# A change to a kernel

A Trainium2 kernel in Tile. Each change is traced through the code before it is run; then its result is given, and at the end why.

## The inputs

From the reference program:

~~~python
D_MODEL = 1024
BATCH = 1
SEQ = 256
DEPTH = 2
GRID_W = 64
CTX_LEN = 256
EPS = 1e-6
ROPE_BASE = 10000.0
ATTN_BLOCK = 128
A_HEADS = 4
A_DK = 128
A_DV = 128
A_WIDTH = A_HEADS * A_DK
HGRN_CHUNK = 16
B_HEADS = 4
B_HALF = 64
B_DV = 2 * B_HALF
B_WIDTH = B_HEADS * B_DV
EVEN_IN = 5 * A_WIDTH + 3 * B_WIDTH
C_HEADS = 16
C_KV_HEADS = 4
C_HEAD_DIM = 64
C_WINDOW = 128
ODD_IN = (C_HEADS + 2 * C_KV_HEADS) * C_HEAD_DIM
N_EXPERTS = 16
N_GROUPS = 4
EXPERTS_PER_GROUP = N_EXPERTS // N_GROUPS
TOP_K = 2
D_EXPERT = 1024
MOE_BLOCK = 128
N_EVEN = (DEPTH + 1) // 2
N_ODD = DEPTH // 2
F32 = jnp.float32
HEAD_DIM = 64
ATT_HEADS = D_MODEL // HEAD_DIM
ATT_WIDTH = ATT_HEADS * HEAD_DIM
ROT_DIM = HEAD_DIM // 4
ROPE_THETA = 500000.0
DILATED_PATTERNS = ((128, 1), (512, 4), (2048, 16))
MAX_REACH = 2048
Q_BLOCK = 128
SSM_WIDTH = D_MODEL // 2
SSM_GROUP = 16
SSM_GROUPS = SSM_WIDTH // SSM_GROUP
SSM_STATE = 64
POOL_WIDTH = 2 * D_MODEL
POOL_WINDOWS = (2, 4, 8, 16)
RMS_EPS = 1e-6
def setup_inputs(seed=0):
    out = dict(first_inputs(seed))
    for name, value in second_inputs(seed + 1).items():
        if name != "x":
            out[name + "_2"] = value
    return out
def setup_inputs(seed=0):
    import zlib
    import numpy as np
    out = dict(_drawn_inputs(seed))
    spreads = {}
    factors = {'hgrn_lb_logits': 8.0,
     'hgrn_onorm_g': 3.212,
     'swa_sink': 8.0,
     'ssm_a_re_2': 200.0,
     'ssm_glu_b_2': 8.0,
     'ssm_a_im_2': 33.768,
     'ssm_log_dt_2': 39.192,
     'ssm_b_re_2': 46.664,
     'ssm_b_im_2': 46.32,
     'ssm_c_re_2': 47.344,
     'ssm_c_im_2': 46.896}
    for name, (base, spread) in spreads.items():
        noise = np.random.default_rng([zlib.crc32(name.encode()), seed]).standard_normal(out[name].shape)
        drawn = base * np.exp(spread * noise) if base else spread * noise
        out[name] = __import__('jax').numpy.asarray(drawn.astype(out[name].dtype))
    for name, factor in factors.items():
        out[name] = (out[name] * factor).astype(out[name].dtype)
    return out
~~~

## The kernel

This version passes the check below. Parts that the changes do not touch are left out, as marked.

~~~python
import math
from contextlib import ExitStack
import numpy as np
import concourse.bass as bass
import concourse.tile as tile
from concourse import mybir
from concourse._compat import with_exitstack
from concourse.bass import ds
F32 = mybir.dt.float32
F32R = mybir.dt.float32r
BF16 = mybir.dt.bfloat16
I32 = mybir.dt.int32
# ... lines 13 to 16 left out
P = 128
D = 1024
NE = 16
# ... lines 20 to 36 left out
    same = (i[:, None] // CH) == (i[None, :] // CH)
# ... lines 38 to 76 left out
class Kern:
    NW = 14
    def __init__(self, ctx, tc, a, out, dbg=None):
# ... lines 80 to 82 left out
        self.R = ctx.enter_context(tc.tile_pool(name="R", bufs=1))
        self.W = ctx.enter_context(tc.tile_pool(name="W", bufs=self.NW))
        self.hl = ctx.enter_context(tc.tile_pool(name="hl", bufs=3))
# ... lines 86 to 95 left out
        at = 0
# ... lines 97 to 102 left out
        on = C.tile([P, P], BF16, name="ones_b")
# ... lines 104 to 141 left out
    def split(self, v, perm=False):
        nc = self.nc
        k, c = v.shape[1], v.shape[2]
        h = self.hl.tile([P, 1024], F32R, name="wh", tag="wh")[:, :k * c].rearrange("p (k c) -> p k c", k=k)
        l = self.hl.tile([P, 1024], F32R, name="wl", tag="wl")[:, :k * c].rearrange("p (k c) -> p k c", k=k)
# ... lines 147 to 158 left out
    def rows(self, W, K, c0, cn=512, perm=False):
# ... lines 160 to 175 left out
    def feat(self, outs, W, K, c0, x, xs, cn=512, perm=False, chk=False):
# ... lines 177 to 181 left out
    def tokm(self, outs, W, K, c0, x, ts, cn=512, chk=False):
# ... lines 183 to 187 left out
    def rsqrt(self, v, shape):
# ... lines 189 to 194 left out
        for _ in range(3):
# ... lines 196 to 263 left out
        W = self.a["ada_w"][layer]
# ... lines 265 to 302 left out
    def mod_row(self, layer, r, v, tag, bufs=2, pool=None):
# ... lines 304 to 329 left out
    def router_prep(self, layer, NT):
# ... lines 331 to 349 left out
        self.XG = [self.W.tile([P, 2, D], F32, name="xg", tag="w") for _ in range(nr)]
        self.rss = self.C.tile([P, NT, 2], F32, name="rss", tag="rss", bufs=1)
        self.NT = NT
# ... lines 353 to 372 left out
        nc, ps, wk, NT = self.nc, self.ps, self.wk, self.NT
# ... lines 374 to 391 left out
    def layer0(self):
        nc, tc, a = self.nc, self.tc, self.a
        with ExitStack() as st:
# ... lines 395 to 398 left out
            hu = [[self.unit("hT%s%d" % (s, i), F32R) for i in range(2)] for s in "hl"]
# ... lines 400 to 408 left out
            for _ in self.ada_group(0, 0):
# ... lines 410 to 431 left out
            def acc2(tag):
                return [ps.tile([P, 512], F32, name="mm", tag=tag, bufs=4 if tag == "up" else 2) for _ in range(2)]
# ... lines 434 to 446 left out
            Y = [self.R.tile([P, D], F32, name="Y", tag="big", bufs=5) for _ in range(4)]
# ... lines 448 to 638 left out
        on = wk.tile([P, P], F32, name="ong", bufs=1)
# ... lines 640 to 703 left out
    def route(self, NT, CB):
# ... lines 705 to 812 left out
        R=dict(idx=idx,wts=wts,cnt=cnt,mxi=mxi,ex=ex,pl=pl,inn=inn,tokf=tokf,wrow=wrow,oh=oh_)
# ... lines 814 to 824 left out
    def ffn(self, layer, NT, CB, rs, after, side=None):
        nc, tc, a = self.nc, self.tc, self.a
        wg, wu, wd = a["moe_w_gate"][layer], a["moe_w_up"][layer], a["moe_w_down"][layer]
        with ExitStack() as st:
# ... lines 829 to 855 left out
            R = self.route(NT, CB)
# ... lines 857 to 874 left out
            over = lambda: self.overflow(NT, CB, wg, wu, wd, h2d, R, self.K, add1)
            if big:
                self.run_moe(NT, wg, wu, wd, h2d, yd, R, add, add_ps, over, after)
            else:
                self.run_small(NT, wg, wu, wd, R, add_ps, over, after, side)
# ... lines 880 to 883 left out
            xh, xl = u[:, 0], u[:, 1]
            xg = w.tile([P, D], F32, name="xg", tag="yg", bufs=self.ygb)
            nc.gpsimd.indirect_dma_start(out=xg[:], out_offset=None, in_=h2d[:, :], in_offset=bass.IndirectOffsetOnAxis(ap=idx[:, e:e + 1], axis=0))
            for q in range(2):
                tp = ps.tile([P, 4, P], F32, name="tp", tag="tp", bufs=self.tpb)
                for c in range(4):
                    nc.tensor.transpose(tp[:, c, :], xg[:, (q * 4 + c) * P:(q * 4 + c + 1) * P], ident)
                self.split_evac(xh[:, q * 4:q * 4 + 4, :], xl[:, q * 4:q * 4 + 4, :], tp)
            return (xh, xl)
        xT = w.tile([P, 8, CB], F32, name="xT", tag="xT", bufs=2)
        xg = w.tile([P, 512], F32, name="xg", tag="yg", bufs=self.ygb)
        nc.gpsimd.indirect_dma_start(out=xg[:], out_offset=None, in_=h2d.rearrange("t (h c) -> (t h) c", h=2), in_offset=bass.IndirectOffsetOnAxis(ap=idx[:, e:e + 1], axis=0))
        tp = ps.tile([P, 4, P], F32, name="tp", tag="tp", bufs=self.tpb)
        for c in range(4):
            nc.tensor.transpose(tp[:, c, :], xg[:, c * P:(c + 1) * P], ident)
        nc.vector.tensor_copy(xT.rearrange("p (h c) s -> p c h s", h=2), tp.rearrange("p c (h s) -> p c h s", h=2))
        return xT
    def mm(self, CB, out, x, load):
        nc = self.nc
        for k0 in range(0, 8, 2):
            v = load(k0)
            for k in range(k0, k0 + 2):
                if CB == 128:
                    h, l = self.split(v[:, k - k0:k - k0 + 1])
                    for f in range(2):
                        cs = slice(f * 512, (f + 1) * 512)
                        self.mm3(out[:, f], x[0][:, k], x[1][:, k], h[:, 0, cs], l[:, 0, cs], k == 0, k == 7)
                else:
                    for f in range(2):
                        nc.tensor.matmul(out[f * 64:f * 64 + 64, :], x[:, k, :], v[:, k - k0, f * 512:(f + 1) * 512], start=(k == 0), stop=(k == 7))
    def gu(self, CB, xT, lg, lu):
        nc, w, ps = self.nc, self.wk, self.ps
        shp = [P, 2, 512] if CB == 128 else [P, 512]
        nb = 1
        G = ps.tile(shp, F32, name="G", tag="G", bufs=nb)
        self.mm(CB, G, xT, lg)
        s = w.tile(shp, F32, name="s", tag="s", bufs=1 if CB == 128 else 2)
        U = ps.tile(shp, F32, name="U", tag="U", bufs=nb)
        if CB == 128:
            for h in range(2):
                self.last_a = nc.scalar.activation(s[:, h], G[:, h], AF.Silu).ins
            self.mm(CB, U, xT, lu)
            for h in range(2):
                self.last_v = nc.vector.tensor_tensor(s[:, h], s[:, h], U[:, h], op=OP.mult).ins
        else:
            nc.scalar.activation(s, G, AF.Silu)
            self.mm(CB, U, xT, lu)
            self.last_v = nc.vector.tensor_tensor(s, s, U, op=OP.mult).ins
        return s
    def down(self, CB, s, ld, store, slot):
        nc, w, ps, ident = self.nc, self.wk, self.ps, self.ident
        if CB == 128:
            u = self.hu[slot % 2]
            hT = (u[:, 0], u[:, 1])
            for q in range(2):
                tp = ps.tile([P, 4, P], F32, name="tp", tag="tp", bufs=self.tpb)
                for c in range(4):
                    nc.tensor.transpose(tp[:, c, :], s[:, q, c * P:(c + 1) * P], ident)
                self.split_evac(hT[0][:, q * 4:q * 4 + 4, :], hT[1][:, q * 4:q * 4 + 4, :], tp)
        else:
            hT = w.tile([P, 8, CB], F32, name="hTe", tag="hTe", bufs=2)
            tp = ps.tile([P, 4, P], F32, name="tp", tag="tp", bufs=self.tpb)
            for c in range(4):
                nc.tensor.transpose(tp[:, c, :], s[:, c * P:(c + 1) * P], ident)
            nc.vector.tensor_copy(hT.rearrange("p (h c) s -> p c h s", h=2), tp.rearrange("p c (h s) -> p c h s", h=2))
        shp = [P, 2, 512] if CB == 128 else [P, 512]
        Y = ps.tile(shp, F32, name="Y", tag="Y", bufs=1)
        self.mm(CB, Y, hT, ld)
        if store is None:
            return Y
        y = w.tile(shp, F32, name="y", tag="yg", bufs=self.ygb)
        if CB == 128:
            nc.vector.tensor_copy(y[:, 0], Y[:, 0])
            nc.scalar.copy(y[:, 1], Y[:, 1])
        else:
            nc.vector.tensor_copy(y, Y)
        store(y)
    def run_moe(self, NT, wg, wu, wd, h2d, yd, R, add, add_ps, over, after):
        nc, tc, w, ps, CB = self.nc, self.tc, self.wk, self.ps, P
        ld = lambda W: (lambda k: self.wload(W, k, 2, 0, D))
# ... lines 964 to 971 stand in the diff
            if e == NE - 1:
                with tc.issue_after(self.last_a):
                    for t, y in zip(order, got):
                        for r in range(2):
                            nc.scalar.mul(y[:, r], y[:, r], R["ws"][:, r, t:t + 1])
                        add(t, y)
            if e + 1 < NE:
# ... lines 979 to 996 stand in the diff
                nc.tensor.matmul(o[:, c], ohT[:, t], yh[c], start=True, stop=False)
                nc.tensor.matmul(o[:, c], ohT[:, t], yl[c], start=False, stop=True)
            for c in range(2):
                add_ps(t, c, o[:, c])
    def run_small(self, NT, wg, wu, wd, R, add_ps, over, after, side=None):
        nc, w, ps, CB = self.nc, self.wk, self.ps, 64
        ld = lambda W: (lambda k: self.wload(W, k, 2, 0, D))
        acc = [[ps.tile([P, 512], F32, name="acc", tag="acc", bufs=2 * NT) for _ in range(2)] for _ in range(NT)]
        tokt = w.tile([P, NT, NE], F32, name="tokt", tag="tokt", bufs=1)
        for t in range(NT):
            nc.vector.tensor_scalar(tokt[:, t], R["tokf"], -float(P * t), None, op0=OP.add)
        def rows(e):
            tp = ps.tile([P, 8, CB], F32, name="xp", tag="tp", bufs=self.tpb)
            for k in range(8):
                for i in range(3):
                    for t in range(NT):
                        nc.tensor.matmul(tp[:, k, :], self.hb[t][i][:, k * P:(k + 1) * P], R["oh"][:, t, e, :CB],
                                         start=(i == 0 and t == 0), stop=(i == 2 and t == NT - 1))
            xT = w.tile([P, 8, CB], F32, name="xT", tag="xT", bufs=2)
            self.last_v = nc.vector.tensor_copy(xT, tp).ins
            return xT
        def sums(e, Y):
            ohT = w.tile([P, NT, P], F32R, name="ohT", tag="ohT", bufs=2)
            for t in range(NT):
                nc.vector.tensor_scalar(ohT[:, t], self.K["iota"], tokt[:, t, e:e + 1], None, op0=OP.is_equal)
            yh = w.tile([P, 512], F32R, name="yh", tag="yh", bufs=2)
            yl = w.tile([P, 512], F32R, name="yl", tag="yl", bufs=2)
            wr = R["wrow"][:, e:e + 1]
            nc.scalar.mul(yh, Y, wr)
            nc.vector.scalar_tensor_tensor(yl, Y, wr, yh.bitcast(F32), op0=OP.mult, op1=OP.subtract)
            def f():
                for y in (yh, yl):
                    for t in range(NT):
                        for c in range(2):
                            r = slice(64 * c, 64 * c + 64)
                            nc.tensor.matmul(acc[t][c], ohT[r, t], y[r], start=(e == 0 and y is yh), stop=(e == NE - 1 and y is yl))
            return f
# ... lines 1034 to 1041 stand in the diff
                while self.side_step(side):
                    pass
            s = self.gu(CB, xT, ld(wg[e]), ld(wu[e]))
            if pend:
                pend()
            for _ in range(2):
                if side and 0 < e < NE - 1:
                    self.side_step(side)
# ... lines 1050 to 1055 stand in the diff
            for c in range(2):
                add_ps(t, c, acc[t][c])
    def side_step(self, side):
        with self.tc.issue_after(self.last_v):
            return next(side, True) is None
    def overflow(self, NT, CB, wg, wu, wd, h2d, R, consts, add):
        nc,w,tc=self.nc,self.wk,self.tc
        CO=NT*P-CB; nb=CO//CB
        mreg=nc.values_load(R['mxi'][:1,0:1],min_val=0,max_val=NT*P)
        with tc.If(mreg>CB):
            tabo=tc.dram_tile([NE*CO,1],I32,name="tabo%d"%CB); ydo=tc.dram_tile([NE*CO,D],F32,name="ydo%d"%CB)
            z=w.tile([P,D],F32,name="zo",tag="yg",bufs=self.ygb)
            nc.vector.memset(z,0.0)
            for i in range(NE*CO//P): nc.sync.dma_start(ydo[i*P:(i+1)*P,:],z)
            zi=w.tile([P,NE*CO//P],I32,name="zi",tag="zi",bufs=1)
            nc.vector.memset(zi,0)
            nc.sync.dma_start(tabo.rearrange("(p c) one -> p (c one)",p=P),zi)
            tok=w.tile([P,4],I32,name="tok",tag="tok",bufs=1)
            nc.gpsimd.iota(tok,pattern=[[P,4]],base=0,channel_multiplier=1)
            o=w.tile([P,2,NT],F32,name="dof",tag="dof",bufs=1)
            nc.vector.scalar_tensor_tensor(o,R['ex'],float(CO),R['pl'],op0=OP.mult,op1=OP.add)
            nc.vector.scalar_tensor_tensor(o,R['inn'],float(BIG),o,op0=OP.mult,op1=OP.add)
            do=w.tile([P,2,NT],I32,name="do",tag="do",bufs=1)
            nc.vector.tensor_scalar(do,o,-float(CB),None,op0=OP.add)
            for r in range(2):
                for t in range(NT):
                    nc.gpsimd.indirect_dma_start(out=tabo[:,:],out_offset=bass.IndirectOffsetOnAxis(ap=do[:,r,t:t+1],axis=0),
                        in_=tok[:,t:t+1],in_offset=None,bounds_check=NE*CO-1,oob_is_err=False)
            self.ou=[self.unit("ou%d"%i) for i in range(4)]
            with tc.For_i(0,NE) as e:
                creg=nc.values_load(R['cnt'][:1,ds(e,1)],min_val=0,max_val=NT*P)
                with tc.For_i(0,nb) as b:
                    with tc.If(creg>(b+1)*CB):
                        self.block(CB,CO,e,b,wg,wu,wd,h2d,ydo,tabo,consts)
            for t in range(NT):
                f=None
                for r in range(2):
                    y=w.tile([P,D],F32,name="yg",tag="yg",bufs=self.ygb)
                    nc.vector.memset(y,0.0)
                    nc.gpsimd.indirect_dma_start(out=y[:],out_offset=None,in_=ydo[:,:],in_offset=bass.IndirectOffsetOnAxis(ap=do[:,r,t:t+1],axis=0),bounds_check=NE*CO-1,oob_is_err=False)
                    if r==0:
                        f=y
                        nc.vector.tensor_scalar(f,y,R['wts'][:,r,t:t+1],None,op0=OP.mult)
                    else:
                        nc.vector.scalar_tensor_tensor(f,y,R['wts'][:,r,t:t+1],f,op0=OP.mult,op1=OP.add)
                add(t,f)
    def block(self, CB, CO, e, b, wg, wu, wd, h2d, yd, tab, consts):
        nc, w = self.nc, self.wk
        ix = w.tile([P, 1], I32, name="ixo", tag="ixo", bufs=1)
        r0 = e * CO + b * CB
        if CB == 128:
            nc.gpsimd.dma_start(ix, tab[ds(r0, CB), :])
        else:
            nc.gpsimd.dma_start(ix[:64], tab[ds(r0, 64), :])
            nc.gpsimd.dma_start(ix[64:], tab[ds(r0, 64), :])
            nc.vector.tensor_scalar(ix, ix, 2.0, self.K['half'], op0=OP.mult, op1=OP.add)
        def ld(W):
            V = W.rearrange("e (k p) c -> e p k c", p=P)
            def f(k):
                v = self.ou[k // 2].rearrange("p (k c) -> p k c", k=2)
                nc.sync.dma_start(v, V[ds(e, 1), :, k:k + 2, :].rearrange("e p k c -> p (e k) c"))
                return v
            return f
        xT = self.gather(CB, h2d, ix, 0, 0)
        s = self.gu(CB, xT, ld(wg), ld(wu))
        def st(y):
            if CB == 128:
                nc.gpsimd.dma_start(yd[ds(r0, CB), :], y.rearrange("p h c -> p (h c)"))
            else:
                for h in range(2):
                    nc.gpsimd.dma_start(yd[ds(r0, 64), h * 512:(h + 1) * 512], y[h * 64:h * 64 + 64, :])
        self.down(CB, s, ld(wd), st, 0)
    def fetch(self, t, R, yd):
        u = self.W.tile([P, 2, D], F32, name="yg", tag="w")
        for r in range(2):
            self.nc.gpsimd.indirect_dma_start(out=u[:, r], out_offset=None, in_=yd[:, :],
                                              in_offset=bass.IndirectOffsetOnAxis(ap=R["dest"][:, r, t:t + 1], axis=0))
        return u
    def units1(self):
        v4 = lambda t: t.rearrange("p (k c) -> p k c", k=8)
# ... lines 1136 to 1139 left out
    def layer1(self):
        nc, tc, a = self.nc, self.tc, self.a
        with ExitStack() as st:
# ... lines 1143 to 1160 left out
            up = [ps.tile([P, 512], F32, name="mm", tag="up", bufs=4) for _ in range(4)]
# ... lines 1162 to 1177 left out
            def queries(s):
                b = [ps.tile([P, 2, 256], F32, name="qb", tag="mm", bufs=2) for _ in range(2)]
# ... lines 1180 to 1187 left out
            def attend(s, t):
                pT = [self.W.tile([P, 4, 4, P], F32, name="pT", tag="w") for _ in range(2)]
# ... lines 1190 to 1236 left out
            for c in range(2):
                cs = slice(c * 512, (c + 1) * 512)
                o = [ps.tile([P, 512], F32, name="mm", tag="up", bufs=4) for _ in range(2)]
# ... lines 1240 to 1294 left out
    def sincos_small(self, b, n):
        nc, wk = self.nc, self.wk
        tt = self.hl.tile([P, 1024], F32, name="sct", tag="wh")
# ... lines 1298 to 1324 left out
    def ssm_prep(self):
# ... lines 1326 to 1334 left out
        hl = lambda nm, tag: self.hl.tile([P, 1024], F32, name=nm, tag=tag)
        t0 = hl("pr0", "wh")
# ... lines 1337 to 1346 left out
        are, aim, ldt = (wk.tile([P, 16], F32, name="sp%d" % c, bufs=1) for c in range(3))
# ... lines 1348 to 1352 left out
        V.tensor_tensor(ar, are, dt, op=OP.mult)
# ... lines 1354 to 1366 left out
        V.tensor_tensor(den, are, are, op=OP.mult)
# ... lines 1368 to 1371 left out
        V.tensor_tensor(cr, nr, are, op=OP.mult)
# ... lines 1373 to 1375 left out
        V.tensor_tensor(ci, ni, are, op=OP.mult)
# ... lines 1377 to 1380 left out
        tb = hl("pr1", "wl")
        tx = hl("pr2", "wl")
# ... lines 1383 to 1404 left out
        for c, nm in enumerate(("ssm_c_re_2", "ssm_c_im_2")):
            tc_ = hl("pr3", "wl")
# ... lines 1407 to 1425 left out
        for k in range(8):
            n = 2 ** k
            for q in range(4):
# ... lines 1429 to 1433 left out
                et = hl("pr4", "wl").rearrange("p (c j t) -> p c j t", c=2, j=4)
# ... lines 1435 to 1473 left out
    def proj2(self, x, W, K, c0, tag, bufs):
        b = [self.ps.tile([P, 2, 256], F32, name="pj", tag=tag, bufs=bufs) for _ in range(2)]
# ... lines 1476 to 1484 left out
    def even2(self):
        nc, tc, a = self.nc, self.tc, self.a
        with ExitStack() as st:
# ... lines 1488 to 1510 left out
            for s in range(2):
# ... lines 1512 to 1517 left out
                o = [ps.tile([P, 512], F32, name="pv", tag="pj", bufs=4) for _ in range(2)]
# ... lines 1519 to 1526 left out
            o = [ps.tile([P, 512], F32, name="yo", tag="pj", bufs=4) for _ in range(4)]
# ... lines 1528 to 1629 left out
    def odd2(self):
        nc, tc, a = self.nc, self.tc, self.a
        with ExitStack() as st:
# ... lines 1633 to 1667 left out
            def outputs(g, mh, gt):
# ... lines 1669 to 1674 left out
                if g == 0:
                    o = [ps.tile([P, 512], F32, name="yo", tag="yo", bufs=4) for _ in range(4)]
# ... lines 1677 to 1716 left out
~~~

## The check

Each version is built for the chip and then run in the instruction-level simulator with its race detector on. The run must end, and the outputs must be finite and agree with the reference within bounds. A version can fail by a data race, a semaphore race, a deadlock, NaN or inf, wrong values, a read of memory that it has not written, or a refusal by the build. The simulator fills memory that was never written with NaN and refuses most reads of bytes that still belong to an earlier tile. Tile gives a tile its slot at its first write; tiles of one tag take their slots in the order in which the code first writes them, while other ready work may be reordered; a deadlock over slots is found when the kernel is built.

## Change 1, to the kernel above

~~~diff
--- before.py
+++ after.py
@@ -964,8 +964,6 @@
         order = list(range(2, NT)) + [0, 1]
         xT = self.gather(CB, h2d, R["idx"], 0, 0)
         for e in range(NE):
-            if e == NE // 2:
-                over()
             if e == NE - 1:
                 got = [self.fetch(t, R, yd) for t in order]
             s = self.gu(CB, xT, ld(wg[e]), ld(wu[e]))
@@ -979,18 +977,20 @@
                 xT = self.gather(CB, h2d, R["idx"], e + 1, e + 1)
                 self.down(CB, s, ld(wd[e]), lambda y: nc.gpsimd.dma_start(yd[e * CB:e * CB + CB, :], y.rearrange("p h c -> p (h c)")), e)
         Y = self.down(CB, s, ld(wd[e]), None, e)
-        after()
         last = slice(NE - 1, NE)
-        ohT = w.tile([P, NT, P], F32R, name="ohT", tag="s", bufs=1)
+        u = self.W.tile([P, 2048], F32R, name="ohT", tag="w")
+        ohT = u[:, :NT * P].rearrange("p (t c) -> p t c", t=NT)
         for t in range(NT):
             f = w.tile([P, 1], F32, name="tokt", tag="tokt", bufs=2)
             nc.vector.tensor_scalar(f, R["tokf"][:, last], -float(P * t), None, op0=OP.add)
             nc.vector.tensor_scalar(ohT[:, t], self.K["iota"], f, None, op0=OP.is_equal)
-        yh = [self.hl.tile([P, 1024], F32R, name="yh", tag="wh")[:, :512] for _ in range(2)]
-        yl = [self.hl.tile([P, 1024], F32R, name="yl", tag="wl")[:, :512] for _ in range(2)]
+        yu = self.W.tile([P, 4, 512], F32R, name="yhl", tag="w")
+        yh, yl = [yu[:, c] for c in range(2)], [yu[:, 2 + c] for c in range(2)]
         for c in range(2):
             nc.scalar.mul(yh[c], Y[:, c], R["wrow"][:, last])
             nc.vector.scalar_tensor_tensor(yl[c], Y[:, c], R["wrow"][:, last], yh[c].bitcast(F32), op0=OP.mult, op1=OP.subtract)
+        over()
+        after()
         for i, t in enumerate(order):
             o = ps.tile([P, 2, 512], F32, name="yo", tag="GUYG"[i], bufs=1)
             for c in range(2):
@@ -1034,8 +1034,6 @@
         xT = rows(0)
         pend = None
         for e in range(NE):
-            if e == NE // 2:
-                over()
             if e == NE - 2:
                 self.gains2()
             if side and e == NE - 1:
@@ -1050,6 +1048,7 @@
             if e + 1 < NE:
                 xT = rows(e + 1)
             pend = sums(e, self.down(CB, s, ld(wd[e]), None, e))
+        over()
         after()
         pend()
         for t in range(NT):
~~~

### Trace

1. The diff, hunk by hunk.
- Hunk 1 (`run_moe`): `over()` leaves the expert loop at `e == 8`.
- Hunk 2 (`run_moe`): `after()` moves down. `ohT` moves from tag "s" of `wk` to a unit of pool `W` (tag "w", 14 slots). `yh`, `yl` move from `hl` (tags "wh", "wl") to one `W` unit `yu`. `over()` and `after()` now stand between the writes of `yh`/`yl` and the final matmuls.
- Hunk 3 (`run_small`): `over()` leaves the loop at `e == 8`.
- Hunk 4 (`run_small`): `over()` is called after the loop, before `after()` and `pend()`.

2. Shapes of the new tiles. `u` is [128, 2048] F32R, 8 KiB per partition. `yu` is [128, 4, 512], also 8 KiB. Both equal the existing "w" tile `[P, 2, D]` F32, so the slot size stays. The tags "GUYG" admit at most four entries in `order`, and `tok` is [P, 4], so NT is at most 4. `u[:, :NT * P]` covers columns 0 to 511. `yh` is `yu[:, 0]`, `yu[:, 1]`; `yl` is `yu[:, 2]`, `yu[:, 3]`. These four ranges are disjoint.

3. Who writes before the reads? `tensor_scalar(ohT[:, t], ...)` writes each t from 0 to NT-1, and the matmuls read only `ohT[:, t]`. Columns 512 to 2047 of `u` are never read. `nc.scalar.mul(yh[c], ...)` writes `yh[c]`, and `scalar_tensor_tensor(yl[c], ...)` reads it with one PSUM input, `Y[:, c]`. Engines and dtypes are unchanged, and Tile orders the ScalarE write and VectorE read on `yu`. Every byte read has a writer under its name.

4. Why the moves matter in `run_moe`. With CB = 128 the If body runs `block`, then `gu`, which allocates tag "s" with `bufs=1`, and `mm` calls `self.split`, which takes "wh" and "wl". An `ohT` in tag "s" living across the If would block `s` for ever. The line `u = self.W.tile([P, 2048], F32R, name="ohT", tag="w")` removes that cycle, and `yu` does the same for "wh"/"wl".

5. PSUM tag "Y" in `run_moe`. `down` allocates `Y` with `bufs=1`, and the If body allocates "Y" again through `self.down(CB, s, ld(wd), st, 0)`. The readers of the last `Y` are the `mul` and `scalar_tensor_tensor` for c = 0, 1. Both are written before `over()`, so the slot can be released ahead of the block. The `o` tiles take G, U, Y, G for i = 0 to 3 after the block, and each is read by `add_ps` in its own trip. No cycle forms.

6. Pool `W` at the If in `run_moe`. Live across it, of the tiles allocated in the printed lines: `u` and `yu`, two units. The `got` tiles, four at most, are consumed by `add(t, y)` at `e == 15`, before the If. Inside: `self.ou`, four calls of `self.unit`. The body of `unit` is left out, as is the owner of `self.hu` and `self.XG`. If all four come from "w", the printed holders count 2 + 4 = 6 of 14. Expert weight units are all read before the If, whereas at `e == 8` the same four competed with the weight stream. Printed holders stay well below 14.

7. `after()` in `run_moe` now runs with `u` and `yu` held. Its body is left out. The printed lines give it 12 remaining units less any persistent ones, and it gains the four "wh"/"wl" slots that `yh`/`yl` no longer take. No conflict shows in the printed lines.

8. Data read by `overflow` at its new time. It reads `R['mxi']`, `R['ex']`, `R['pl']`, `R['inn']`, `R['cnt']`, `R['wts']` and `h2d`. `route` writes the `R` tiles before the loop, and no printed line in trips 8 to 15 overwrites them. `over()` precedes `after()` in both functions, so whatever `after()` reuses comes later. The sums through `add1`, `add` and `add_ps` commute up to rounding.

9. `run_small`, tiles that live across the If. After trip e = 15, `pend` holds `ohT`, `yh`, `yl` (tags with `bufs=2`), and the If body allocates none of these tags. Before the change, at e = 8, the `pend` of trip 7 crossed the If likewise, since `pend()` is called after `gu`. `Y` of trip 15 is read in `sums` by `nc.scalar.mul(yh, Y, wr)` and the `yl` instruction, both written before `over()`, so "Y" is free for `block`.

10. Tags "xT", "s", "hTe", "tp" in `run_small`. At e = 15 the guard `if e + 1 < NE` makes no new `xT`, and the last one is read in `gu`. Both "xT" slots are free for `gather`; one was held before. `s` and `hT` of trip 15 are read in `down`. Slot pressure inside the block falls.

11. Can the open accumulation on `acc` be broken? `acc[t][c]` starts at `e == 0 and y is yh` and stops in the final `pend()`, after the If. The Trainium skill, PSUM — Partial Sum Buffer, states that a starting matmul clears the written bits over its own bank only. The block's starting matmuls go to G, U, Y and tp. With NT = 2 the banks are acc 4, G, U, Y one each and tp one: 8. `acc` is live throughout, so its four banks belong to no other tile. The bits survive.

12. G, U, Y inside the small block write `out[f * 64:f * 64 + 64, :]` with `start=(k == 0)`: quadrants 0-1 for f = 0 and 2-3 for f = 1. The same page holds groups in different quadrants independent.

13. Interaction with `side` and `gains2`. Both now run before the overflow sum rather than after or around it. `side` is drained at `e == NE - 1`, so no half-finished generator holds a tile at the If on its account; earlier it was mid-way. `gains2` at e = 14 may leave a result live across the If, and it may prepare a factor that `add1` uses. The bodies of `gains2`, `add1` and `add_ps` are left out. Any effect on values needs `mxi > CB`, and whether these inputs enter the branch cannot be computed from the printed lines.

14. Removed blocks and neighbours. The removed `over()` took a scheduling fence out of the middle of the loop. Dependencies across trips 7 and 8 rest on tile access history: the `yd` stores and the `fetch` reads at e = 15 are DRAM accesses on one tensor, and stores of trips 8 to 14 never had that fence. `self.last_a` and `self.last_v` are now set only by main-loop instructions when `issue_after` uses them in the loop. No explicit semaphore is touched.

15. Weighing. No printed line yields a race, an unwritten read or a slot cycle. The riskiest new access is `u` and `yu` held across `over()` and `after()`; it is closed by their move to tag "w" with 14 slots and by the reads of `Y` standing before `over()`. The residual risks are a slot deadlock through `gains2`, `after` or `unit`, then wrong values through `add1`, all in omitted lines. The forecast is a pass.

Verdict before the run: it passes the check (chance of passing: 72 in 100).

### Result

The version passed the check.

## Why change 1 passed

A near version deadlocked:

~~~text
DeadlockException: Deadlock detected!
Tile wh_9518 (needed by I-9342, BassTileConditionalBlock from kernel.py::1063) is waiting for a slot of tag 'wh' (without tag= or offset=, a tile's tag is its name) of pool 'hl' (bufs=3); only 2 of that tag's slots are held (by yh_9320, yh_9321), but this control-flow block can't start until as many are free as its body uses.
If the tiles on a line above must be live at the same time, raise bufs= for their tag or give some of them another tag.
  line 1711, in kernel: with tile.TileContext(nc) as tc:
~~~

From that version to this one:

~~~diff
--- before.py
+++ after.py
@@ -979,11 +979,12 @@
         Y = self.down(CB, s, ld(wd[e]), None, e)
         last = slice(NE - 1, NE)
-        ohT = self.W.tile([P, 4 * NT, P], F32R, name="ohT", tag="w")
+        u = self.W.tile([P, 2048], F32R, name="ohT", tag="w")
+        ohT = u[:, :NT * P].rearrange("p (t c) -> p t c", t=NT)
         for t in range(NT):
             f = w.tile([P, 1], F32, name="tokt", tag="tokt", bufs=2)
             nc.vector.tensor_scalar(f, R["tokf"][:, last], -float(P * t), None, op0=OP.add)
             nc.vector.tensor_scalar(ohT[:, t], self.K["iota"], f, None, op0=OP.is_equal)
-        yh = [self.hl.tile([P, 1024], F32R, name="yh", tag="wh")[:, :512] for _ in range(2)]
-        yl = [self.hl.tile([P, 1024], F32R, name="yl", tag="wl")[:, :512] for _ in range(2)]
+        yu = self.W.tile([P, 4, 512], F32R, name="yhl", tag="w")
+        yh, yl = [yu[:, c] for c in range(2)], [yu[:, 2 + c] for c in range(2)]
         for c in range(2):
             nc.scalar.mul(yh[c], Y[:, c], R["wrow"][:, last])
~~~

The weak place is `over()` in `run_moe`, which now opens `tc.If(mreg>CB)` while `ohT`, `yh` and `yl` still wait for the final matmuls. The rule comes from the message: a control-flow block cannot start until as many slots of a tag are free as its body uses.

With CB = 128 the body reaches `mm`, whose `self.split` takes "wh" and "wl" tiles from `hl` (`bufs=3`). The near version kept `yh = [self.hl.tile(..., tag="wh")[:, :512] for _ in range(2)]`. So yh_9320 and yh_9321 held 2 of 3 slots, leaving 1, and their matmul readers come after the block. wh_9518, likely a `split` tile of the body, could not be placed for I-9342. `yl` stands the same way on "wl", which the message does not name.

`yu = self.W.tile([P, 4, 512], F32R, name="yhl", tag="w")` keeps it right: all 3 slots are free at the If, and "w" has 14. In the kernel before the change the same `hl` lines were safe because `over()` ran at `e == NE // 2`, before `yh` was first written.

Leaving `ohT` in tag "s" (`bufs=1`) would block `gu`'s `s` likewise (not run). The pass settles nothing about the chip.

The trace in hindsight. The forecast was right. Step 4 decided it by naming `yu` as what frees "wh"/"wl" for `split` inside the If; it did not state the message's rule, under which one free slot of 3 is too few. Step 7 is false where it says `after()` gains four "wh"/"wl" slots: before the change `after()` stood ahead of the first writes of `yh` and `yl`, so they took none from it. Step 6 is false where it says the owner of `self.XG` is left out: `router_prep` prints `self.XG` as `nr` tiles of tag "w" of `W`, so the count of 6 of 14 omits them if they live to the If, which the printed lines do not show. Neither slip changes the forecast.

Steps 6, 7 and 13 rested on left-out lines (`unit`, `after`, `gains2`, `add1`, `add_ps`), and step 11's total of 8 banks assumed `tpb` = 1 and NT = 2, neither printed. The build settles the slot doubts of steps 6, 7 and 13 and the PSUM fit. The doubt over values through `add1` stays open, since no run shows the branch being entered.

To carry over. When a `tc.If` is moved, list the tiles written before it and read after it, and check per tag that the remaining free slots cover what the body uses. One free slot of 3 was not enough here.
